# A change to a kernel

A Trainium2 kernel in raw Bass. Each change is traced through the code before it is run; then its result is given, and at the end why.

## The inputs

From the reference program:

~~~python
D_MODEL = 1024
BATCH = 1
SEQ = 512
DEPTH = 1
DEC_BATCH = 8
DEC_SEQ = 4
PAST_LEN = 2048
PAGE_SIZE = 128
HEAD_DIM = 64
HEADS_PER_GROUP = 8
DIL_GROUPS = ((128, 1), (512, 4), (2048, 16))
N_DIL = len(DIL_GROUPS)
N_ATTN_HEADS = N_DIL * HEADS_PER_GROUP
ATTN_WIDTH = N_ATTN_HEADS * HEAD_DIM
ATTN_OUT = HEADS_PER_GROUP * HEAD_DIM
ROT_DIM = HEAD_DIM // 4
ROPE_THETA = 500000.0
QUERY_BLOCK = 128
CONV_WIDTH = D_MODEL
CONV_K = 3
N_EXPERT_GROUPS = 4
EXPERTS_PER_GROUP = 4
TOP_K_IN_GROUP = 2
D_EXPERT = 512
RMS_EPS = 1e-6
IN_COLS = 3 * CONV_WIDTH + 3 * ATTN_WIDTH + 2 * D_MODEL
kernel_name = 'hybrid_conv_dilattn_hmoe_step'
~~~

The reference program's inputs, by name, type and shape:

~~~text
x_prompt: float32 [1, 512, 1024]
x_sample: float32 [8, 4, 1024]
cache_k1: float32 [1, 8, 128, 8, 64]
cache_v1: float32 [1, 8, 128, 8, 64]
cache_k2: float32 [1, 8, 512, 8, 64]
cache_v2: float32 [1, 8, 512, 8, 64]
cache_k3: float32 [1, 8, 2048, 8, 64]
cache_v3: float32 [1, 8, 2048, 8, 64]
state_conv: float32 [1, 8, 2, 1024]
c_prompt: float32 [1, 1024]
c_sample: float32 [8, 1024]
norm1_g: float32 [1, 1024]
norm2_g: float32 [1, 1024]
normf_g: float32 [1024]
w_ada: float32 [1, 1024, 6144]
b_ada: float32 [1, 6144]
w_in: float32 [1, 1024, 9728]
conv_w: float32 [1, 3, 1024]
w_conv_out: float32 [1, 1024, 1024]
w_attn_out: float32 [1, 512, 1024]
w_o: float32 [1, 1024, 1024]
w_rg: float32 [1, 1024, 4]
b_rg: float32 [1, 4]
w_re: float32 [1, 1024, 16]
b_re: float32 [1, 16]
w1: float32 [1, 4, 4, 1024, 512]
w3: float32 [1, 4, 4, 1024, 512]
w2: float32 [1, 4, 4, 512, 1024]
~~~

## The kernel

This version passes the check below. Parts that the changes do not touch are left out, as marked.

~~~python
from contextlib import ExitStack
import concourse.bass as bass
from concourse import mybir
F32 = mybir.dt.float32
F32R = mybir.dt.float32r
BF16 = mybir.dt.bfloat16
U16 = mybir.dt.uint16
I32 = mybir.dt.int32
ALU = mybir.AluOpType
ACT = mybir.ActivationFunctionType
AX = mybir.AxisListType
P = 128
D = 1024
KC = D // P
SEQ = 512
DEC_B, DEC_T = 8, 4
NS = DEC_B * DEC_T
NT = SEQ + NS
HALF = NT // 2
TILES = SEQ // P
HD = 64
HEADS = 8
GROUPS = 3
AC = HEADS * HD // P
WINDOWS = (128, 512, 2048)
SCALE = HD ** -0.5
EPS = 1e-6
NEG = -3.0e38
NE, DE = 16, 512
# ... lines 30 to 41 left out
C_P = 4 * KC
D_P = KC
A0, C0 = B_P, B_P + A_P
D0 = C0 + C_P
N_P = D0 + D_P
RING = 4
# ... lines 48 to 57 stand in the diff
UNITS = TILES
# ... lines 59 to 68 stand in the diff
    prompt_kv = ((k1_p, v1_p), (k2_p, v2_p), (k3_p, v3_p))
# ... lines 70 to 74 left out
    class Region:
        def __init__(self, at):
            self.at = at
        def __call__(self, name, shape, dt=F32):
            n = 2 if dt in (BF16, U16) else 4
            for s in shape[1:]:
                n *= s
            t = nc.alloc_sbuf_tensor_at(name, shape, dt, offset=self.at)
            self.at += -(-n // 32) * 32
            assert self.at <= top, (name, self.at, top)
            return t
    keep = Region(base)
    ident = keep("ident", [P, P])
    small = keep("small", [P, 96])
# ... lines 89 to 95 stand in the diff
    last2 = keep("last2", [P, KC, 2 + 2 * DEC_B])
    stat = keep("stat", [P, 8])
    rstd = keep("rstd", [P, 8])
# ... lines 99 to 101 left out
    adar = Region(yb_at)("adar", [P, RING, 2, BLOCK])
    yb = keep("yb", [P, KC, NT])
# ... lines 104 to 109 stand in the diff
    c_region = keep.at
    QB = keep("QB", [P, GROUPS, AC, DEC_B, NS])
# ... lines 112 to 139 left out
    nb = r("nb", [P, 2])
# ... lines 141 to 175 left out
    ybHi = Region(toks_at)("ybHi", [P, KC, NT], F32R)
    ybLo = Region(yb_at)("ybLo", [P, KC, NT], F32R)
# ... lines 178 to 189 stand in the diff
    h2_at = r.at
    mixHi = r("mixHi", [P, KC, NT], F32R)
    bcp = r("bcp", [P, KC, P])
    bcs = r("bcs", [P, KC, NS])
    op = r("op", [P, 2, NT])
# ... lines 195 to 232 stand in the diff
    xgT = r("xgT", [P, 2, KC, TS])
# ... lines 234 to 240 left out
    r = Region(h2_at)
    e2Hi = r("e2Hi", [P, FC, D], F32R)
# ... lines 243 to 251 stand in the diff
    yb2 = r("yb2", [P, TILES + 1, D])
    junk3 = r("junk3", [P, D])
    psum = nc.alloc_psum_tensor("psum", [P, 8, 512], F32)
# ... lines 255 to 265 left out
    w1_v = w1[0].rearrange("g e (k p) f -> (g e) p k f", p=P)
    w3_v = w3[0].rearrange("g e (k p) f -> (g e) p k f", p=P)
    w2_v = w2[0].rearrange("g e (k p) f -> (g e) p k f", p=P)
    xp_v = x_prompt[0].rearrange("(n b a) d -> a b n d", b=4, a=TILES)
    yp_v = y_prompt[0].rearrange("(n b a) d -> a b n d", b=4, a=TILES)
    xall_v = x_prompt[0].rearrange("(n b a) d -> b n a d", b=4, a=TILES)
    xs_v = x_sample.rearrange("b q d -> (b q) d")
    ys_v = y_sample.rearrange("b q d -> (b q) d")
    def ada_source(nb, j):
        return wada[:, 2 * j:2 * j + 2, BLOCK * nb:BLOCK * nb + BLOCK]
# ... lines 276 to 294 left out
    SHIFTS = []
# ... lines 296 to 306 left out
        src = caches[0][kv][0, :, DEC_T:].rearrange("b r h d -> b (r h d)")
# ... lines 308 to 348 left out
        c, r_ = divmod(G - SLOTS_B, SLOTS_B)
# ... lines 350 to 353 left out
    with ExitStack() as ctx:
        def sem(name):
            return ctx.enter_context(nc.semaphore(name))
# ... lines 357 to 359 left out
        ada_in = [sem(f"ada_in{k}") for k in range(4)]
# ... lines 361 to 367 left out
        ada_pe = sem("ada_pe")
        ada_ev = sem("ada_ev")
        mrow_done = sem("mrow_done")
        mT_pe = sem("mT_pe")
        sq_done = sem("sq_done")
        ms_done = sem("ms_done")
        sqrt_done = sem("sqrt_done")
# ... lines 375 to 383 left out
        grp = sem("grp")
        bank_free = [sem("bank_free0"), sem("bank_free1")]
# ... lines 386 to 434 left out
        g_lo = sem("g_lo")
        xr_in = sem("xr_in")
        late_in = sem("late_in")
        op_done = sem("op_done")
        opT_pe = sem("opT_pe")
        x2_half = sem("x2_half")
        x2_done = sem("x2_done")
        op_half = sem("op_half")
# ... lines 443 to 455 stand in the diff
        pos_pe = sem("pos_pe")
# ... lines 457 to 462 left out
        e1_in = [sem("e1_in0"), sem("e1_in1")]
        e3_in = [sem("e3_in0"), sem("e3_in1")]
        e2_in = [sem("e2_in0"), sem("e2_in1")]
# ... lines 466 to 505 left out
        def _(sp):
# ... lines 507 to 542 left out
            for m in range(RING, C0):
# ... lines 544 to 546 left out
                if m == RING:
                    sp.wait_ge(ada_pe, len(ADA_FIRST))
# ... lines 549 to 556 stand in the diff
                if m < SHIFTS_AB + RING:
                    dst, src = SHIFTS[m - RING]
                    sp.dma_start(dst, src).then_inc(shift_out, 16)
# ... lines 560 to 583 left out
            with sp.Fori(0, KC - 1) as f:
                for j in range(RING):
                    shift_v3(bass.ds(f, 1), j)
                    sp.wait_ge(lo_done, 4 * f + (C0 + j + 1))
                    src, dst = branch_source(j, bass.ds(f * P + P, P))
                    sp.dma_start(dst, src).then_inc(raw_in[j], 16)
            for m in range(D0, N_P):
# ... lines 591 to 629 stand in the diff
            sp.dma_start(xg[:, 0, :], x_rows[2 * TS:3 * TS, :]).then_inc(xg_in[0], 16)
            with sp.Fori(1, pairs) as jp:
                for q in range(2):
                    e = sp.value_load(tab[0:1, bass.ds(2 * jp + q, 1)], min_val=0, max_val=NE - 1)
                    sp.wait_ge(a_pe, 2 * jp + (q - 1))
                    sp.dma_start(e1[:, q], w1_v[bass.ds(e, 1)].rearrange("e p k f -> (e p) k f")).then_inc(e1_in[q], 16)
# ... lines 636 to 656 left out
        def _(pe):
# ... lines 658 to 666 left out
            def modulation(bank, ring):
                for kk in range(2):
                    for j in range(RING):
                        mm = pe.matmul(psum[NS * j:NS * j + NS, bank, :], cT[:, 2 * j + kk, :], ring[:, j, kk, :],
                                       start=(kk == 0), stop=(kk == 1))
                mm.then_inc(ada_pe, 1)
# ... lines 673 to 698 left out
            for i in range(1, 4):
# ... lines 700 to 712 stand in the diff
                mm.then_inc(grp, 1)
# ... lines 714 to 889 left out
            def mixed_T(f):
                pe.wait_ge(op_done, f + 1)
                if f >= 1:
                    pe.wait_ge(x2_half, f)
                    pe.wait_ge(x2_done, f)
# ... lines 895 to 908 stand in the diff
                    src, rows_n = (bcp, P) if f % 2 else (bcs, NS)
                    for k in range(KC):
# ... lines 911 to 956 stand in the diff
                for s in range(tt + 1):
                    kk = P if s < TILES else NS
                    pe.matmul(psum[0:n, 5, 16 * tt:16 * tt + 16], (ones_b if s < tt else tri_b)[0:kk, 0:n],
                              chosen[0:kk, s, :], start=(s == 0), stop=(s == tt))
            for s in range(TILES + 1):
                kk = P if s < TILES else NS
# ... lines 963 to 976 stand in the diff
            pe.sem_inc(ye_pe, 4)
            pe.sem_inc(xgT_pe, 1)
            def rows_T(slot):
                for k in range(KC):
# ... lines 981 to 987 stand in the diff
                for q in range(2):
# ... lines 989 to 1015 left out
        def _(act):
# ... lines 1017 to 1145 left out
            with act.Fori(0, KC) as f:
                for j in range(RING):
                    split_hi(None, (j + LEAD) % RING, 16 * f + 16 * ((C0 + j + LEAD) // RING + 1), 8 * f + 2 * (C0 + j))
                    for t in range(2):
                        act.wait_ge(grp, 8 * f + (2 * (C0 + j) + t + 1))
# ... lines 1151 to 1153 left out
                            act.wait_ge(g_m1, 2 * f + (t + 3))
# ... lines 1155 to 1180 stand in the diff
            act.activation(rs1[:, 0], rs1[:, 11], ACT.Exp).then_inc(rt_act, 1)
# ... lines 1182 to 1225 left out
        def _(dve):
            local = [0]
            def own(ins):
                local[0] += 1
                ins.then_inc(dve_local, 1)
                dve.wait_ge(dve_local, local[0])
# ... lines 1232 to 1495 left out
            with dve.Fori(0, KC) as f:
                for j in range(RING):
                    split_lo((j + LEAD) % RING, 4 * f + (C0 + j + LEAD + 1))
                    for t in range(2):
# ... lines 1500 to 1502 left out
                        if j == 3:
# ... lines 1504 to 1512 left out
                            dve.tensor_scalar(hi, gmx[:, t, :], 1.0, None, ALU.mult).then_inc(g_hi, 1)
                            dve.wait_ge(g_hi, 2 * f + (t + 1))
                            dve.tensor_tensor(mixLo[:, bass.ds(f, 1), cols].rearrange("p k n -> p (k n)"),
                                              gmx[:, t, :], hi.bitcast(F32), ALU.subtract).then_inc(g_lo, 1)
            own(dve.tensor_scalar(A2[:, :, :], modT[:, 4 * KC:5 * KC, :], 1.0, None, ALU.add))
            own(dve.tensor_tensor(A2[:, :, :], A2[:, :, :], small[:, 56:64].unsqueeze(2).to_broadcast([P, KC, 9]),
# ... lines 1519 to 1525 stand in the diff
                cols = slice(P * f, P * f + P)
                dve.tensor_tensor(x2[:, 0:TILES, cols], psum[:, 2 + f % 2, :].rearrange("p (a n) -> p a n", n=P),
# ... lines 1528 to 1533 stand in the diff
                f = m - D0
# ... lines 1535 to 1537 left out
                for t in range(2):
                    dve.wait_ge(grp, 2 * m + t + 1)
# ... lines 1540 to 1542 left out
                    if t == 1:
                        ins.then_inc(op_half, 1)
                        ins = dve.tensor_tensor(op[:, f % 2, SEQ:NT].rearrange("p (b q) -> p b q", q=DEC_T),
# ... lines 1546 to 1557 stand in the diff
                        dve.tensor_copy(bcp[:, :, :], prm[:, :, 0:1].to_broadcast([P, KC, P])).then_inc(bc_done, 1)
                    else:
# ... lines 1560 to 1606 stand in the diff
            first_best(lg[:, :, 0:4], 0, 3, 2, 3, 4)
# ... lines 1608 to 1618 left out
            for r_ in range(2):
                own(dve.tensor_tensor(onehot[:, r_].rearrange("p t (g e) -> p t g e", g=4),
# ... lines 1621 to 1633 stand in the diff
            own(dve.scalar_tensor_tensor(onehot[:, 3], before, float(TS), ends[:, 5].unsqueeze(1).to_broadcast([P, 5, NE]),
                                         ALU.is_ge, ALU.mult))
            own(dve.tensor_tensor(onehot[:, 3], onehot[:, 3], cst[:, 80:80 + NE].unsqueeze(1).to_broadcast([P, 5, NE]),
# ... lines 1637 to 1646 stand in the diff
            own(dve.tensor_reduce(eidf[:, 0:TABLE], cmpt[:, :, :], AX.X, ALU.add))
# ... lines 1648 to 1653 left out
            own(dve.tensor_reduce(eidf[:, 47:48], eidf[:, 32:32 + more], AX.X, ALU.add))
# ... lines 1655 to 1666 stand in the diff
            dve.wait_ge(rt_act, 2)
# ... lines 1668 to 1674 left out
            def rows_T_copy(slot):
                dve.tensor_copy(xgT[:, slot, 0:4, :].rearrange("p k n -> p (k n)"), psum[:, 0, 0:4 * TS])\
                   .then_inc(xgT_ev, 1)
                dve.tensor_copy(xgT[:, slot, 4:8, :].rearrange("p k n -> p (k n)"), psum[:, 1, 0:4 * TS])\
# ... lines 1679 to 1690 stand in the diff
                        cols = slice(512 * n, 512 * n + 512)
                        dve.wait_ge(hi_done, 4 * jp + (N_P + 2 * q + n + 1))
# ... lines 1693 to 1704 left out
                    dve.tensor_tensor(hidLo[:, q].rearrange("p f n -> p (f n)"), h_q, hi.bitcast(F32),
                                      ALU.subtract).then_inc(g_lo, 1)
                    dve.wait_ge(xgT_pe, 2 * jp + (q + 3))
                    rows_T_copy(1 - q)
# ... lines 1709 to 1715 stand in the diff
                if tt <= TILES:
# ... lines 1717 to 1722 left out
                if tt:
                    dve.wait_ge(f_sq, a + 1)
                    dve.tensor_scalar(stat[0:m, a:a + 1], stat[0:m, a:a + 1], 1.0 / D, EPS, ALU.mult, ALU.add)\
                       .then_inc(ms_done, 1)
# ... lines 1727 to 1733 stand in the diff
        @block.gpsimd
        def _(pool):
            pool.memset(zrow[:, :], 0.0).then_inc(zrow_done, 1)
            pool.wait_ge(ada_pe, len(ADA_FIRST))
# ... lines 1738 to 1793 left out
            for g in range(GROUPS):
                for kv, src in enumerate((kn_rows, vn_rows)):
                    dst = sample_kv[g][kv][0, :, WINDOWS[g] - DEC_T:].rearrange("b q h d -> b (q h d)")
                    pool.dma_start(dst, src[g].rearrange("(b q) n -> b (q n)", q=DEC_T)).then_inc(tail_out, 16)
            pool.wait_ge(lt_ev, 2)
            pool.dma_start(conv_p[0, 0], ltok[0:2, :]).then_inc(conv_out, 16)
            pool.dma_start(conv_s[0].rearrange("b r c -> (b r) c"), ltok[2:18, :]).then_inc(conv_out, 16)
# ... lines 1801 to 1810 stand in the diff
            pairs = pool.value_load(tab[0:1, TABLE:TABLE + 1], min_val=NE // 2, max_val=MAX_PAIRS)
# ... lines 1812 to 1814 left out
            for tt in range(TILES + 1):
                n = P if tt < TILES else NS
                for r_, dst in enumerate((ya, yb2)):
# ... lines 1818 to 1824 stand in the diff
                pool.tensor_tensor(x2[0:n, tt, :], x2[0:n, tt, :], tokt[0:n, 0, :], ALU.mult).then_inc(f_y, 1)
# ... lines 1826 to 1833 left out
def _constants():
# ... lines 1835 to 1868 left out
        own = (new // DEC_T)[None, :] == 4 * half + j[:, None]
# ... lines 1870 to 1876 left out
    small[:, 32:32 + TABLE] = np.arange(TABLE) - NE
# ... lines 1878 to 1889 stand in the diff
    import numpy as _np
# ... lines 1891 to 1904 left out
~~~

## The check

Each version is built for the chip and then run in the instruction-level simulator with its race detector on. The run must end, and the outputs must be finite and agree with the reference within bounds. A version can fail by a data race, a semaphore race, a deadlock, NaN or inf, wrong values, a read of memory that it has not written, or a refusal by the build. The simulator fills memory that was never written with NaN and refuses most reads of bytes that still belong to an earlier tile. The race detector takes semaphore waits and drains, with what follows from them, as order. Queue order serves between TensorE's matmuls and transposes, except in the row-tile case below; on another engine it does not order a compute instruction's write after an earlier compute instruction's read, whatever the distance. It also counts as data races, when nothing orders them, two engines on one PSUM bank and 32-partition quadrant, reads included; two matmuls from different row tiles of one tiling mode into one bank and quadrant; and two Pool instructions in which different Q7 cores both read or both write the same 16 partitions, the cores being counted from each operand's start partition. A wait on an engine's compute instruction covers its earlier compute instructions. Most reads of SBUF or PSUM bytes last written under another tensor's name are refused, padding included.

## Change 1, to the kernel above

~~~diff
--- before.py
+++ after.py
@@ -48,10 +48,8 @@
 LEAD = 3
 BLOCK = 512
 ADA_FIRST = (0, 2, 1, 3)
-ADA_MID = (4, 5, 6, 7, 8, 9)
-ADA_LAST = (10, 11)
-ADA_LEAD = 2
-ADA_AT = {5 * i + 3: nb for i, nb in enumerate(ADA_MID)}
+ADA_MID = (4, 5, 6, 7, 8, 9, 10, 11)
+ADA_AT = {4 * i + 3: nb for i, nb in enumerate(ADA_MID)}
 SLOTS_B = 2 * 9
 UNIT_SLOTS = 4
 DEC_G0 = 2 * 46
@@ -59,10 +57,12 @@
 KEYS_P = SEQ + 2 * P
 KEYS_S = 2 * SEQ + P + GROUPS * NS
 ROT = 8
+XA_AT = {3: (0,), 4: (1,), 5: (2, 3), 6: (4, 5), 7: (6,)}
+XA_BANK = (7, 5, 6, 0, 1, 7, 5, 6)
 def _build(nc, x_prompt, x_sample, cache_k1, cache_v1, cache_k2, cache_v2, cache_k3, cache_v3,
            state_conv, c_prompt, c_sample, norm1_g, norm2_g, normf_g, w_ada, b_ada, w_in, conv_w,
            w_conv_out, w_attn_out, w_o, w_rg, b_rg, w_re, b_re, w1, w3, w2,
-           k_ident, k_tri, k_sel, k_small, k_ropec, k_ropes, k_maskp, k_masks,
+           k_ident, k_tri, k_small, k_ropec, k_ropes, k_maskp, k_masks,
            y_prompt, y_sample, k1_p, v1_p, k2_p, v2_p, k3_p, v3_p, conv_p,
            k1_s, v1_s, k2_s, v2_s, k3_s, v3_s, conv_s):
     caches = ((cache_k1, cache_v1), (cache_k2, cache_v2), (cache_k3, cache_v3))
@@ -89,7 +89,7 @@
     fold = keep("fold", [P, 32])
     cT = keep("cT", [P, KC, 32])
     stT = keep("stT", [P, KC, 2 * DEC_B])
-    modT = keep("modT", [P, 5 * KC, 9])
+    modT = keep("modT", [P, 6 * KC, 9])
     mrow = keep("mrow", [P, BLOCK])
     A1 = keep("A1", [P, KC, 9])
     A2 = keep("A2", [P, KC, 9])
@@ -104,6 +104,7 @@
     hHi = keep("hHi", [P, KC, NT], F32R)
     hraw = Region(keep.at)("hraw", [P, KC, NT])
     hLo = keep("hLo", [P, KC, NT], F32R)
+    wraw_at = keep.at
     wraw = keep("wraw", [P, RING, KC, P])
     whi = keep("whi", [P, RING, KC, P], F32R)
     wlo = keep("wlo", [P, RING, KC, P], F32R)
@@ -178,12 +179,13 @@
     r = Region(c_region)
     mixLo = r("mixLo", [P, KC, NT], F32R)
     x2_at = r.at
+    oHi = r("oHi", [P, AC, NT], F32R)
+    oLo = r("oLo", [P, AC, NT], F32R)
+    assert r.at >= x2_at + TILES * D * 4
     gyc = r("gyc", [P, 2, HALF])
     gsg = r("gsg", [P, 2, HALF])
     gm1 = r("gm1", [P, 2, HALF])
     gmx = r("gmx", [P, 2, HALF])
-    oHi = r("oHi", [P, AC, NT], F32R)
-    oLo = r("oLo", [P, AC, NT], F32R)
     r = Region(x2_at)
     x2 = r("x2", [P, TILES + 1, D])
     tokt = r("tokt", [P, 3, D])
@@ -195,38 +197,40 @@
     assert r.at <= toks_at
     r = Region(toks_at)
     toks = r("toks", [NS, 3, D])
-    wr = r("wr", [P, KC, 20])
+    wr = r("wr", [P, KC, 32])
     tri = r("tri", [P, P])
     tri_b = r("tri_b", [P, P], BF16)
     ones_b = r("ones_b", [P, P], BF16)
     br = r("br", [P, 20])
     cst = r("cst", [P, 96])
-    sel = r("sel", [P, P + NS])
     sqp = r("sqp", [P, TILES + 1, KC])
-    sqj_at = r.at
     sqj = r("sqj", [P, TILES + 1, P], BF16)
-    lgT = Region(sqj_at)("lgT", [20, 2, P])
+    slotf = r("slotf", [P, 2, 5])
+    sloti = r("sloti", [P, 2, 5], I32)
+    cw = r("cw", [P, 2, 5])
+    shx = r("shx", [P, P + NS])
+    brb = r("brb", [P, 2, 20])
     r = Region(h2_at)
     h2 = r("h2", [P, TILES + 1, D])
     lg_at = r.at
     lg = r("lg", [P, 5, 20])
-    rt = r("rt", [P, 24, 5, 4])
+    rt = r("rt", [P, 14, 5, 4])
     rs1 = r("rs1", [P, 12, 5])
     onehot = r("onehot", [P, 4, 5, NE])
     chosen = r("chosen", [P, 5, NE], BF16)
     cmp6 = r("cmp6", [P, NE, COUNT_STEPS])
     ends = r("ends", [P, 7, NE])
+    upto = Region(r.at)("upto", [P, NE, NE])
     cmpt = r("cmpt", [1, TABLE, NE])
     eidf = r("eidf", [1, TABLE + 16])
     tab = r("tab", [1, TABLE + 4], I32)
-    slotf = r("slotf", [P, 2, 5])
-    sloti = r("sloti", [P, 2, 5], I32)
-    cw = r("cw", [P, 2, 5])
     assert r.at <= toks_at
     r = Region(oT_at)
-    e1 = r("e1", [P, 2, KC, DE])
-    e3 = r("e3", [P, 2, KC, DE])
+    e13 = r("e13", [P, 2, 2, KC, DE])
+    e1, e3 = e13[:, :, 0], e13[:, :, 1]
     e2_at = r.at
+    xa = Region(wraw_at - (TILES + 1) * D * 4)("xa", [P, TILES + 1, D])
+    lgr = Region(wraw_at)("lgr", [P, NT])
     e2 = r("e2", [P, 2, FC, D])
     h2T_at = r.at
     xg = r("xg", [TS, 2, D])
@@ -243,9 +247,7 @@
     hidHi = r("hidHi", [P, FC, TS], F32R)
     assert r.at <= lg_at
     r = Region(h2T_at)
-    h2T = r("h2T", [P, 2, KC, P])
-    gate2 = r("gate2", [P, D])
-    adar2 = r("adar2", [P, RING, 2, BLOCK])
+    xaT = r("xaT", [P, KC, NT])
     assert r.at <= x2_at
     r = Region(oT_at)
     ya = r("ya", [P, TILES + 1, D])
@@ -443,13 +445,18 @@
         bc_done = sem("bc_done")
         bcT_pe = sem("bcT_pe")
         bcT_ev = sem("bcT_ev")
+        wr_pad = sem("wr_pad")
         ss2_done = sem("ss2_done")
         h2_done = sem("h2_done")
-        h2T_pe = sem("h2T_pe")
-        h2T_ev = sem("h2T_ev")
+        xa_done = sem("xa_done")
+        xaT_pe = sem("xaT_pe")
+        xaT_act = sem("xaT_act")
+        xaT_dve = sem("xaT_dve")
+        shw_pe = sem("shw_pe")
+        shw_ev = sem("shw_ev")
+        lr_pe = sem("lr_pe")
+        lr_ev = sem("lr_ev")
         lg_pe = sem("lg_pe")
-        lgT_ev = sem("lgT_ev")
-        lgT_pe = sem("lgT_pe")
         rt_dve = sem("rt_dve")
         rt_act = sem("rt_act")
         oh_done = sem("oh_done")
@@ -549,8 +556,9 @@
                     for j in range(RING):
                         sp.dma_start(adar[:, j], ada_source(ADA_MID[0], j)).then_inc(ada_in[0], 16)
                 for j in range(RING):
-                    if ADA_AT.get(m - ADA_LEAD - j, ADA_MID[0]) != ADA_MID[0]:
-                        nb = ADA_AT[m - ADA_LEAD - j]
+                    lead = 3 + (j + 1) // 2
+                    if ADA_AT.get(m - lead, ADA_MID[0]) != ADA_MID[0]:
+                        nb = ADA_AT[m - lead]
                         if j == 0:
                             sp.wait_ge(ada_pe, nb)
                         sp.dma_start(adar[:, j], ada_source(nb, j)).then_inc(ada_in[0], 16)
@@ -591,39 +599,35 @@
                 sp.wait_ge(lo_done, m - RING + 1)
                 sp.dma_start(wraw[:, m % RING], piece_source(m)).then_inc(raw_in[m % RING], 16)
                 if m == D0 + RING - 1:
+                    sp.wait_ge(grp, 2 * (D0 - 1))
+                    for a in (0, 2):
+                        for b in range(4):
+                            sp.dma_start(x2[32 * b:32 * b + 32, a:a + 2, :], xall_v[b][:, a:a + 2, :]).then_inc(xr_in, 16)
+                if m == N_P - 2:
                     sp.wait_ge(grp, 2 * D0)
                     sp.wait_ge(g_lo, 2 * KC)
-                    for a in range(TILES):
-                        for b in range(4):
-                            sp.dma_start(x2[32 * b:32 * b + 32, a, :], xp_v[a, b]).then_inc(xr_in, 16)
                     sp.dma_start(x2[0:NS, TILES, :], xs_v).then_inc(xr_in, 16)
+                    sp.wait_ge(wr_pad, 1)
+                    sp.dma_start(wr[:, :, 0:4], w_rg[0].rearrange("(k p) n -> p k n", p=P)).then_inc(late_in, 16)
+                    sp.dma_start(wr[:, :, 4:20], w_re[0].rearrange("(k p) n -> p k n", p=P)).then_inc(late_in, 16)
             sp.dma_start(tri[:, :], k_tri).then_inc(late_in, 16)
             sp.dma_start(cst[:, :], k_small).then_inc(late_in, 16)
-            sp.dma_start(sel[:, :], k_sel).then_inc(late_in, 16)
-            sp.dma_start(wr[:, :, 0:4], w_rg[0].rearrange("(k p) n -> p k n", p=P)).then_inc(late_in, 16)
-            sp.dma_start(wr[:, :, 4:20], w_re[0].rearrange("(k p) n -> p k n", p=P)).then_inc(late_in, 16)
             sp.dma_start(br[:, 0:4], b_rg.to_broadcast([P, 4])).then_inc(late_in, 16)
             sp.dma_start(br[:, 4:20], b_re.to_broadcast([P, 16])).then_inc(late_in, 16)
             sp.dma_start(e1[:, 0], w1_v[0]).then_inc(e1_in[0], 16)
             sp.dma_start(e3[:, 0], w3_v[0]).then_inc(e3_in[0], 16)
-            sp.dma_start(e1[:, 1], w1_v[1]).then_inc(e1_in[1], 16)
             for j in range(RING):
                 shift_v3(slice(KC - 1, KC), j)
             sp.wait_ge(grp, 2 * N_P)
-            sp.dma_start(gate2[0:NS, :], b_ada[0:1, 5 * D:6 * D].to_broadcast([NS, D])).then_inc(late_in, 16)
-            for j in range(RING):
-                sp.dma_start(adar2[:, j], ada_source(ADA_LAST[0], j)).then_inc(ada_in[0], 16)
             sp.dma_start(e2[:, 0], w2_v[0]).then_inc(e2_in[0], 16)
+            sp.dma_start(e2[:, 1], w2_v[1]).then_inc(e2_in[1], 16)
+            sp.wait_ge(h2_done, TILES + 1)
+            sp.dma_start(e1[:, 1], w1_v[1]).then_inc(e1_in[1], 16)
             sp.dma_start(e3[:, 1], w3_v[1]).then_inc(e3_in[1], 16)
-            sp.dma_start(e2[:, 1], w2_v[1]).then_inc(e2_in[1], 16)
-            sp.wait_ge(ada_pe, ADA_LAST[0] + 1)
-            for j in range(RING):
-                sp.dma_start(adar2[:, j], ada_source(ADA_LAST[1], j)).then_inc(ada_in[0], 16)
+            sp.dma_start(tokt[:, 0, :], normf_g.rearrange("(a n) -> a n", a=1).to_broadcast([P, D])).then_inc(late_in, 16)
             sp.wait_ge(disp_out, 160)
             sp.dma_start(xg[:, 0, :], x_rows[0:TS, :]).then_inc(xg_in[0], 16)
             sp.dma_start(xg[:, 1, :], x_rows[TS:2 * TS, :]).then_inc(xg_in[1], 16)
-            sp.wait_ge(h2_done, TILES + 1)
-            sp.dma_start(tokt[:, 0, :], normf_g.rearrange("(a n) -> a n", a=1).to_broadcast([P, D])).then_inc(late_in, 16)
             sp.wait_ge(tab_done, 1)
             pairs = sp.value_load(tab[0:1, TABLE:TABLE + 1], min_val=NE // 2, max_val=MAX_PAIRS)
             sp.wait_ge(xgT_pe, 2)
@@ -700,13 +704,15 @@
                 first_modulation(i)
             pe.wait_ge(xT_ev[0], TILES + 1)
             pe.wait_ge(xT_ev[1], TILES + 1)
-            def project(m, slot, xhi, xlo, t, k_n=KC, free=None, fresh=False):
+            def project(m, slot, xhi, xlo, t, k_n=KC, free=None, fresh=False, mixed=False):
                 if free is not None:
                     pe.wait_ge(bank_free[t], free)
                 cols = slice(HALF * t, HALF * t + HALF)
                 for k in range(k_n):
                     if fresh:
                         pe.wait_ge(hlo_done, k + 1)
+                    if mixed:
+                        pe.wait_ge(g_lo, 2 * k + t + 1)
                     for n, (w, x) in enumerate(((whi, xhi), (wlo, xhi), (whi, xlo))):
                         mm = pe.matmul(psum[:, t, 0:HALF], w[:, slot, k, :], x[:, k, cols],
                                        start=(k == 0 and n == 0), stop=(k == k_n - 1 and n == 2))
@@ -895,14 +901,24 @@
                 for a in range(TILES):
                     pe.transpose(psum[:, 2 + f % 2, P * a:P * a + P], op[:, f % 2, P * a:P * a + P], ident[:, :])
                 pe.transpose(psum[0:NS, 4, 0:P], op[:, f % 2, SEQ:NT], ident[:, :]).then_inc(opT_pe, 1)
+            def rows_shift(f):
+                if f == 5:
+                    pe.wait_ge(late_in, 96)
+                    for kk in range(2):
+                        for j in range(RING):
+                            mm = pe.matmul(psum[NS * j:NS * j + NS, 7, 0:9], wr[:, 4 * kk + j, :],
+                                           modT[:, 3 * KC + 4 * kk + j, :], start=(kk == 0), stop=(kk == 1))
+                    mm.then_inc(shw_pe, 1)
+                if f == 6:
+                    pe.wait_ge(shw_ev, 2)
+                    pe.matmul(psum[:, 7, 32:52], shx[:, 0:P], fold[:, 0:20], start=True, stop=True)
+                    pe.matmul(psum[0:NS, 7, 64:84], shx[:, P:P + NS], fold[:, 0:20], start=True, stop=True)\
+                        .then_inc(shw_pe, 1)
             for m in range(D0, N_P):
                 pe.wait_ge(lo_done, m + 1)
-                if m == D0:
-                    pe.wait_ge(g_lo, 2 * KC)
-                for t in range(2):
-                    project(m, m % RING, mixHi, mixLo, t, free=m)
                 f = m - D0
-                if 1 <= f < 5:
+                project(m, m % RING, mixHi, mixLo, 0, free=m, mixed=(m == D0))
+                if 1 <= f < 7:
                     pe.wait_ge(bc_done, f)
                     if f >= 2:
                         pe.wait_ge(bcT_ev, f - 1)
@@ -911,46 +927,54 @@
                         mm = pe.transpose(psum[0:rows_n, 5 + k // 4, P * (k % 4):P * (k % 4) + P], src[:, k, :],
                                           ident[:, :])
                     mm.then_inc(bcT_pe, 1)
+                rows_shift(f)
                 if f >= 1:
                     mixed_T(f - 1)
+                project(m, m % RING, mixHi, mixLo, 1, free=m, mixed=(m == D0))
+            def channels_T(k):
+                pe.wait_ge(xa_done, k + 1)
+                bank = XA_BANK[k]
+                if k == 0:
+                    pe.wait_ge(shw_ev, 4)
+                elif k < 3:
+                    pe.wait_ge(bcT_ev, 6)
+                elif k < 5:
+                    pe.wait_ge(bank_free[bank], N_P)
+                else:
+                    pe.wait_ge(xaT_act, k - 4)
+                for a in range(TILES):
+                    mm = pe.transpose(psum[:, bank, P * a:P * a + P], xa[:, a, P * k:P * k + P], ident[:, :])
+                mm.then_inc(xaT_pe, 1)
+            channels_T(0)
+            channels_T(1)
             mixed_T(KC - 1)
-            def router(tt):
-                n = P if tt < TILES else NS
-                pe.wait_ge(h2T_ev, tt + 1)
-                if tt >= 2:
-                    pe.wait_ge(lgT_ev, tt - 1)
-                for k in range(KC):
-                    mm = pe.matmul(psum[0:20, 5 + tt % 2, 0:n], wr[:, k, :], h2T[:, tt % 2, k, 0:n],
-                                   start=(k == 0), stop=(k == KC - 1))
-                mm.then_inc(lg_pe, 1)
-            def router_T(tt):
-                n = P if tt < TILES else NS
-                pe.wait_ge(lgT_ev, tt + 1)
-                pe.transpose(psum[0:n, 4, 32 * tt:32 * tt + 20], lgT[:, tt % 2, 0:n], ident[0:20, 0:20])\
-                    .then_inc(lgT_pe, 1)
+            for k in range(2, KC):
+                channels_T(k)
             pe.wait_ge(x2_half, KC)
             pe.wait_ge(x2_done, KC)
-            pe.wait_ge(late_in, 128)
+            for k in range(KC):
+                mm = pe.transpose(psum[:, 4, NS * k:NS * k + NS], xa[0:NS, TILES, P * k:P * k + P], ident[0:NS, 0:NS])
+            mm.then_inc(xaT_pe, 1)
+            def router(kk, bank, at, cols):
+                for j in range(RING):
+                    k = 4 * kk + j
+                    mm = pe.matmul(psum[NS * j:NS * j + NS, bank, at:at + cols.stop - cols.start], wr[:, k, :],
+                                   xaT[:, k, cols], start=(kk == 0), stop=(kk == 1))
+                return mm
+            pe.wait_ge(xaT_act, 4)
+            router(0, 3, 0, slice(0, SEQ))
+            pe.wait_ge(xaT_act, 6)
+            pe.wait_ge(xaT_dve, 2)
+            router(1, 3, 0, slice(0, SEQ)).then_inc(lr_pe, 1)
+            pe.wait_ge(xaT_dve, 3)
+            router(0, 4, 256, slice(SEQ, NT))
+            router(1, 4, 256, slice(SEQ, NT)).then_inc(lr_pe, 1)
             for tt in range(TILES + 1):
                 n = P if tt < TILES else NS
-                pe.wait_ge(h2_done, tt + 1)
-                if tt >= 2:
-                    pe.wait_ge(h2T_ev, tt - 1)
-                for k in range(KC):
-                    mm = pe.transpose(psum[:, 2 * (tt % 2) + k // 4, P * (k % 4):P * (k % 4) + n],
-                                      h2[0:n, tt, P * k:P * k + P], ident[0:n, 0:n])
-                mm.then_inc(h2T_pe, 1)
-                if tt >= 1:
-                    router(tt - 1)
-                if tt >= 2:
-                    router_T(tt - 2)
-            router(TILES)
-            router_T(TILES - 1)
-            router_T(TILES)
-            def last_gate_rows(nb):
-                pe.wait_ge(ada_in[0], 64 * (nb - 2))
-                modulation(2 + nb - ADA_LAST[0], adar2)
-            last_gate_rows(ADA_LAST[0])
+                pe.wait_ge(lr_ev, 1 if tt < TILES else 2)
+                mm = pe.matmul(psum[0:n, 2, 32 * tt:32 * tt + 20], lgr[:, P * tt:P * tt + n], fold[:, 0:20],
+                               start=True, stop=True)
+            mm.then_inc(lg_pe, 1)
             pe.wait_ge(oh_done, 1)
             for tt in range(TILES + 1):
                 n = P if tt < TILES else NS
@@ -963,14 +987,6 @@
                 mm = pe.matmul(psum[:, 6, 0:16], ones_b[0:kk, :], chosen[0:kk, s, :],
                                start=(s == 0), stop=(s == TILES))
             mm.then_inc(pos_pe, 1)
-            last_gate_rows(ADA_LAST[1])
-            pe.wait_ge(mrow_done, len(ADA_FIRST) + 3)
-            def last_gate():
-                for banks, cols, rows_n in (((6, 7), slice(0, P), P), ((3, 5), slice(P, P + NS), NS)):
-                    for n in range(2):
-                        mm = pe.matmul(psum[0:rows_n, banks[n], :], sel[:, cols], gate2[:, 512 * n:512 * n + 512],
-                                       start=True, stop=True)
-                    mm.then_inc(bcT_pe, 1)
             pe.wait_ge(tab_done, 1)
             pairs = pe.value_load(tab[0:1, TABLE:TABLE + 1], min_val=NE // 2, max_val=MAX_PAIRS)
             pe.sem_inc(ab_pe, 2)
@@ -981,7 +997,6 @@
                     mm = pe.transpose(psum[:, k // 4, TS * (k % 4):TS * (k % 4) + TS],
                                       xg[:, slot, P * k:P * k + P], ident[0:TS, 0:TS])
                 mm.then_inc(xgT_pe, 1)
-            last_gate()
             pe.wait_ge(xg_in[0], 16)
             rows_T(0)
             with pe.Fori(0, pairs) as jp:
@@ -1155,26 +1170,33 @@
                         act.activation((gsg if j % 2 else gyc)[:, t, :], psum[:, t, 0:HALF],
                                        ACT.Sigmoid if j % 2 else ACT.Copy).then_inc(bank_free[t], 1)
             split_hi_at(D0 + LEAD)
+            def channels(k):
+                act.wait_ge(xaT_pe, k + 1)
+                act.activation(xaT[:, k, 0:SEQ], psum[:, XA_BANK[k], :], ACT.Copy).then_inc(xaT_act, 1)
             for f in range(KC):
                 if D0 + LEAD + 1 + f < N_P:
                     split_hi_at(D0 + LEAD + 1 + f)
+                if f == KC - 1:
+                    act.activation(rstd[:, TILES + 1:8], stat[:, TILES + 1:8], ACT.Sqrt).then_inc(sqrt_done, 1)
+                    for k in range(4):
+                        channels(k)
                 act.wait_ge(x2_half, f + 1)
                 act.wait_ge(x2_done, f + 1)
                 if f:
                     act.wait_ge(ss2_done, (TILES + 1) * f)
-                for tt in range(TILES + 1):
+                for tt in range(TILES + 1 if f < KC - 1 else 3):
                     n = P if tt < TILES else NS
                     act.activation(sqj[0:n, tt, :], x2[0:n, tt, P * f:P * f + P], ACT.Square,
                                    accum_out=sqp[0:n, tt, f:f + 1]).then_inc(ss2_done, 1)
+            channels(5)
+            channels(7)
             act.wait_ge(ms_done, 2)
+            act.wait_ge(sqrt_done, 2)
             act.activation(rstd[:, :], stat[:, :], ACT.Sqrt).then_inc(sqrt_done, 1)
-            for tt in range(TILES + 1):
-                n = P if tt < TILES else NS
-                act.wait_ge(h2T_pe, tt + 1)
-                if tt >= 2:
-                    act.wait_ge(lg_pe, tt - 1)
-                src = psum[:, 2 * (tt % 2):2 * (tt % 2) + 2, :].rearrange("p b (k n) -> p (b k) n", n=P)
-                act.activation(h2T[:, tt % 2, :, 0:n], src[:, :, 0:n], ACT.Copy).then_inc(h2T_ev, 1)
+            act.wait_ge(lr_pe, 1)
+            act.activation(lgr[:, 0:SEQ], psum[:, 3, :], ACT.Copy).then_inc(lr_ev, 1)
+            act.wait_ge(lr_pe, 2)
+            act.activation(lgr[:, SEQ:NT], psum[:, 4, 256:256 + NS], ACT.Copy).then_inc(lr_ev, 1)
             act.wait_ge(rt_dve, 1)
             act.activation(rt[:, 1], rt[:, 0], ACT.Exp).then_inc(rt_act, 1)
             act.wait_ge(rt_dve, 2)
@@ -1519,7 +1541,7 @@
                                   ALU.mult))
             def residual(f):
                 if f == 0:
-                    dve.wait_ge(xr_in, 16 * (4 * TILES + 1))
+                    dve.wait_ge(xr_in, 16 * 9)
                 dve.wait_ge(opT_pe, f + 1)
                 if f == 0:
                     own(dve.memset(sqp[:, :, :], 1.0))
@@ -1528,6 +1550,14 @@
                                   x2[:, 0:TILES, cols], ALU.add).then_inc(x2_half, 1)
                 dve.tensor_tensor(x2[0:NS, TILES, cols], psum[0:NS, 4, 0:P], x2[0:NS, TILES, cols], ALU.add)\
                    .then_inc(x2_done, 1)
+            def scaled(f):
+                cols = slice(P * f, P * f + P)
+                dve.wait_ge(x2_half, f + 1)
+                dve.wait_ge(x2_done, f + 1)
+                dve.tensor_tensor(xa[:, 0:TILES, cols], x2[:, 0:TILES, cols],
+                                  tokt[:, 0, cols].unsqueeze(1).to_broadcast([P, TILES, P]), ALU.mult)
+                dve.tensor_tensor(xa[0:NS, TILES, cols], x2[0:NS, TILES, cols], toks[:, 0, cols], ALU.mult)\
+                   .then_inc(xa_done, 1)
             for m in range(D0, N_P):
                 if m + LEAD < N_P:
                     split_lo((m + LEAD) % RING, m + LEAD + 1)
@@ -1546,12 +1576,19 @@
                                                 psum[:, t, n:HALF].rearrange("p (b q) -> p b q", q=DEC_T),
                                                 gate[:, 1:9].unsqueeze(2).to_broadcast([P, DEC_B, DEC_T]), ALU.mult)
                     ins.then_inc(bank_free[t], 1)
+                    if t == 0:
+                        if f == 0:
+                            dve.memset(wr[:, :, 20:32], 0.0).then_inc(wr_pad, 1)
+                        if f >= 1:
+                            residual(f - 1)
+                        for n in XA_AT.get(f, ()):
+                            scaled(n)
                 dve.wait_ge(bank_free[0], m + 1)
                 dve.wait_ge(bank_free[1], m + 1)
                 dve.wait_ge(op_half, f + 1)
                 dve.sem_inc(op_done, 1)
-                if f < 4:
-                    prm = (A2[:, :, :], modT[:, 3 * KC:4 * KC, :])[f // 2]
+                if f < 6:
+                    prm = (A2[:, :, :], modT[:, 3 * KC:4 * KC, :], modT[:, 5 * KC:6 * KC, :])[f // 2]
                     if f >= 2:
                         dve.wait_ge(bcT_pe, f - 1)
                     if f % 2 == 0:
@@ -1560,47 +1597,64 @@
                         dve.tensor_copy(bcs[:, :, :].rearrange("p k (b q) -> p k b q", q=DEC_T),
                                         prm[:, :, 1:9].unsqueeze(3).to_broadcast([P, KC, DEC_B, DEC_T]))\
                            .then_inc(bc_done, 1)
-                if 1 <= f < 5:
+                if 1 <= f < 7:
                     dve.wait_ge(bcT_pe, f)
                     rows_n = P if f % 2 else NS
                     dve.tensor_copy((tokt if f % 2 else toks)[:, (f - 1) // 2, :],
                                     psum[0:rows_n, 5:7, :].rearrange("p b n -> p (b n)")).then_inc(bcT_ev, 1)
-                if f >= 1:
-                    residual(f - 1)
+                    dve.wait_ge(bcT_ev, f)
+                if f == 5:
+                    dve.wait_ge(shw_pe, 1)
+                    dve.tensor_copy(shx[:, 0:P], psum[:, 7, 0:1].to_broadcast([P, P])).then_inc(shw_ev, 1)
+                    dve.tensor_copy(shx[:, P:P + NS].rearrange("p (b q) -> p b q", q=DEC_T),
+                                    psum[:, 7, 1:9].unsqueeze(2).to_broadcast([P, DEC_B, DEC_T])).then_inc(shw_ev, 1)
+                if f == 6:
+                    dve.wait_ge(late_in, 96)
+                    dve.wait_ge(shw_pe, 2)
+                    dve.tensor_tensor(brb[:, 0], psum[:, 7, 32:52], br[:, :], ALU.add).then_inc(shw_ev, 1)
+                    dve.tensor_tensor(brb[0:NS, 1], psum[0:NS, 7, 64:84], br[0:NS, :], ALU.add).then_inc(shw_ev, 1)
             residual(KC - 1)
+            scaled(KC - 1)
+            for n, k in enumerate((4, 6)):
+                dve.wait_ge(xaT_pe, k + 1)
+                dve.tensor_copy(xaT[:, k, 0:SEQ], psum[:, XA_BANK[k], :]).then_inc(xaT_dve, 1)
+            dve.wait_ge(xaT_pe, KC + 1)
+            dve.tensor_copy(xaT[:, :, SEQ:NT], psum[:, 4, 0:NS * KC].rearrange("p (k n) -> p k n", n=NS))\
+               .then_inc(xaT_dve, 1)
+            dve.wait_ge(ss2_done, (TILES + 1) * (KC - 1) + 3)
+            last = slice(P * (KC - 1), P * KC)
+            for tt in range(3, TILES + 1):
+                n = P if tt < TILES else NS
+                own(dve.tensor_tensor_reduce(out=sqj[0:n, tt, :], in0=x2[0:n, tt, last], in1=x2[0:n, tt, last], scale=1.0,
+                                             scalar=0.0, op0=ALU.mult, op1=ALU.add, accum_out=sqp[0:n, tt, KC - 1:KC]))
+            own(dve.tensor_reduce(stat[:, 0:TILES + 1], sqp[:, :, :], AX.X, ALU.add))
+            dve.tensor_scalar(stat[:, :], stat[:, :], 1.0 / D, EPS, ALU.mult, ALU.add).then_inc(ms_done, 1)
             own(dve.memset(ones_b[:, :], 1.0))
             own(dve.memset(lg[:, :, :], 0.0))
-            dve.wait_ge(late_in, 128)
             own(dve.tensor_copy(tri_b[:, :], tri[:, :]))
-            dve.wait_ge(ss2_done, (TILES + 1) * KC)
-            own(dve.tensor_reduce(stat[:, 0:TILES + 1], sqp[:, :, :], AX.X, ALU.add))
-            dve.tensor_scalar(stat[:, :], stat[:, :], 1.0 / D, EPS, ALU.mult, ALU.add).then_inc(ms_done, 1)
-            dve.wait_ge(sqrt_done, 2)
+            own(dve.tensor_tensor(upto[:, :, :], cst[:, 80:80 + NE].unsqueeze(2).to_broadcast([P, NE, NE]),
+                                  cst[:, 80:80 + NE].unsqueeze(1).to_broadcast([P, NE, NE]), ALU.is_ge))
+            dve.wait_ge(sqrt_done, 3)
             own(dve.reciprocal(rstd[:, :], rstd[:, :]))
-            for tt in range(TILES + 1):
+            def normed(tt):
                 n = P if tt < TILES else NS
-                tab_ = tokt if tt < TILES else toks
-                own(dve.scalar_tensor_tensor(h2[0:n, tt, :], x2[0:n, tt, :], rstd[0:n, tt:tt + 1], tab_[0:n, 0, :],
-                                             ALU.mult, ALU.mult))
-                dve.tensor_tensor(h2[0:n, tt, :], h2[0:n, tt, :], tab_[0:n, 1, :], ALU.add).then_inc(h2_done, 1)
-            for tt in range(TILES + 1):
-                n = P if tt < TILES else NS
-                dve.wait_ge(lg_pe, tt + 1)
-                if tt >= 2:
-                    dve.wait_ge(lgT_pe, tt - 1)
-                dve.tensor_copy(lgT[:, tt % 2, 0:n], psum[0:20, 5 + tt % 2, 0:n]).then_inc(lgT_ev, 1)
-            dve.wait_ge(lgT_pe, TILES + 1)
+                dve.scalar_tensor_tensor(h2[0:n, tt, :], xa[0:n, tt, :], rstd[0:n, tt:tt + 1],
+                                         (tokt if tt < TILES else toks)[0:n, 1, :], ALU.mult, ALU.add).then_inc(h2_done, 1)
+            normed(0)
+            dve.wait_ge(lg_pe, 1)
             own(dve.tensor_tensor(lg[:, 0:TILES, :],
-                                  psum[:, 4, 0:32 * TILES].rearrange("p (t n) -> p t n", n=32)[:, :, 0:20],
-                                  br[:, :].unsqueeze(1).to_broadcast([P, TILES, 20]), ALU.add))
-            own(dve.tensor_tensor(lg[0:NS, TILES, :], psum[0:NS, 4, 32 * TILES:32 * TILES + 20], br[0:NS, :], ALU.add))
+                                  psum[:, 2, 0:32 * TILES].rearrange("p (t n) -> p t n", n=32)[:, :, 0:20],
+                                  rstd[:, 0:TILES].unsqueeze(2).to_broadcast([P, TILES, 20]), ALU.mult))
+            own(dve.tensor_tensor(lg[:, 0:TILES, :], lg[:, 0:TILES, :],
+                                  brb[:, 0].unsqueeze(1).to_broadcast([P, TILES, 20]), ALU.add))
+            own(dve.scalar_tensor_tensor(lg[0:NS, TILES, :], psum[0:NS, 2, 32 * TILES:32 * TILES + 20],
+                                         rstd[0:NS, TILES:TILES + 1], brb[0:NS, 1], ALU.mult, ALU.add))
             tok4 = [P, 5, 4]
             rev = cst[:, 0:4].unsqueeze(1).to_broadcast(tok4)
             def first_best(values, diff, best, mark, pick, key):
                 own(dve.tensor_reduce(rs1[:, best], values, AX.X, ALU.max))
                 own(dve.tensor_tensor(rt[:, diff], values, rs1[:, best].unsqueeze(2).to_broadcast(tok4), ALU.subtract))
-                own(dve.tensor_scalar(rt[:, mark], rt[:, diff], 0.0, None, ALU.is_equal))
-                own(dve.tensor_tensor(rt[:, mark], rt[:, mark], rev, ALU.mult))
+                own(dve.scalar_tensor_tensor(rt[:, mark], rt[:, diff], 0.0, rev, ALU.is_equal, ALU.mult))
                 own(dve.tensor_reduce(rs1[:, key], rt[:, mark], AX.X, ALU.max))
                 own(dve.tensor_tensor(rt[:, pick], rt[:, mark], rs1[:, key].unsqueeze(2).to_broadcast(tok4),
                                       ALU.is_equal))
@@ -1621,13 +1675,14 @@
                                       rt[:, 3].unsqueeze(3).to_broadcast(tok16),
                                       rt[:, 8 if r_ == 0 else 13].unsqueeze(2).to_broadcast(tok16), ALU.mult))
             dve.tensor_tensor(chosen[:, :, :], onehot[:, 0], onehot[:, 1], ALU.add).then_inc(oh_done, 1)
+            normed(1)
             dve.wait_ge(pos_pe, 1)
             own(dve.tensor_tensor(cmp6[:, :, :], psum[:, 6, 0:16].unsqueeze(2).to_broadcast([P, NE, COUNT_STEPS]),
                                   cst[:, 8:8 + COUNT_STEPS].unsqueeze(1).to_broadcast([P, NE, COUNT_STEPS]), ALU.is_gt))
             own(dve.tensor_reduce(ends[:, 0], cmp6[:, :, :], AX.X, ALU.add))
-            for n, sh in enumerate((1, 2, 4, 8)):
-                own(dve.tensor_copy(ends[:, n + 1, 0:sh], ends[:, n, 0:sh]))
-                own(dve.tensor_tensor(ends[:, n + 1, sh:NE], ends[:, n, sh:NE], ends[:, n, 0:NE - sh], ALU.add))
+            own(dve.tensor_tensor(upto[:, :, :], upto[:, :, :], ends[:, 0].unsqueeze(1).to_broadcast([P, NE, NE]),
+                                  ALU.mult))
+            own(dve.tensor_reduce(ends[:, 4], upto[:, :, :], AX.X, ALU.add))
             own(dve.tensor_tensor(ends[:, 5], ends[:, 4], ends[:, 0], ALU.subtract))
             own(dve.tensor_tensor(ends[:, 5], ends[:, 5], cst[:, 64:64 + NE], ALU.add))
             before = psum[:, 5, 0:80].rearrange("p (t n) -> p t n", n=16)
@@ -1637,10 +1692,12 @@
                                   ALU.add))
             own(dve.scalar_tensor_tensor(onehot[:, 3], onehot[:, 3], float(TS), before, ALU.mult, ALU.add))
             for r_ in range(2):
-                own(dve.tensor_tensor(onehot[:, 2], onehot[:, r_], onehot[:, 3], ALU.mult))
-                own(dve.tensor_reduce(slotf[:, r_], onehot[:, 2], AX.X, ALU.add))
-                own(dve.tensor_copy(sloti[:, r_], slotf[:, r_]))
+                own(dve.tensor_tensor(onehot[:, r_], onehot[:, r_], onehot[:, 3], ALU.mult))
+            own(dve.tensor_reduce(slotf[:, :, :], onehot[:, 0:2], AX.X, ALU.add))
+            own(dve.tensor_copy(sloti[:, :, :], slotf[:, :, :]))
             dve.sem_inc(slot_done, 1)
+            for tt in range(2, TILES + 1):
+                normed(tt)
             shape = [1, TABLE, NE]
             own(dve.tensor_tensor(cmpt[:, :, :], ends[0:1, 4].unsqueeze(1).to_broadcast(shape),
                                   cst[0:1, 32:32 + TABLE].unsqueeze(2).to_broadcast(shape), ALU.is_le))
@@ -1655,12 +1712,6 @@
             own(dve.tensor_scalar(eidf[:, 47:48], eidf[:, 47:48], float(NE // 2), None, ALU.add))
             own(dve.tensor_copy(tab[:, TABLE:TABLE + 1], eidf[:, 47:48]))
             dve.sem_inc(tab_done, 1)
-            dve.wait_ge(ada_pe, 12)
-            dve.wait_ge(late_in, 128)
-            rows4 = psum[:, 2:4, :].rearrange("p b n -> p (b n)")
-            dve.tensor_tensor(gate2[0:NS, :], rows4[0:NS, :], gate2[0:NS, :], ALU.add).then_inc(mrow_done, 1)
-            dve.tensor_copy(gate2[NS:2 * NS, :], rows4[NS:2 * NS, :]).then_inc(mrow_done, 1)
-            dve.tensor_copy(gate2[2 * NS:P, :], rows4[2 * NS:P, :]).then_inc(mrow_done, 1)
             dve.wait_ge(rt_act, 1)
             own(dve.tensor_reduce(rs1[:, 5], rt[:, 1], AX.X, ALU.add))
             own(dve.reciprocal(rs1[:, 6], rs1[:, 5]))
@@ -1679,12 +1730,7 @@
                    .then_inc(xgT_ev, 1)
             dve.wait_ge(xgT_pe, 2)
             rows_T_copy(0)
-            dve.wait_ge(bcT_pe, 5)
-            dve.tensor_copy(tokt[:, 2, :], psum[:, 6:8, :].rearrange("p b n -> p (b n)")).then_inc(bcT_ev, 1)
-            dve.wait_ge(bcT_pe, 6)
-            for n, bank in enumerate((3, 5)):
-                dve.tensor_copy(toks[:, 2, 512 * n:512 * n + 512], psum[0:NS, bank, :]).then_inc(bcT_ev, 1)
-            dve.wait_ge(bcT_ev, 7)
+            dve.wait_ge(bcT_ev, 6)
             with dve.Fori(0, pairs) as jp:
                 for q in range(2):
                     for n in range(2):
@@ -1709,7 +1755,7 @@
                     dve.wait_ge(ye_pe, 4 * jp + (2 * q + 6))
                     dve.wait_ge(ye_out[q], 16 * jp + 16)
                     dve.tensor_copy(yev[:, q, 512:1024], psum[0:TS, 7, :]).then_inc(ye_ev1, 1)
-            dve.wait_ge(late_in, 144)
+            dve.wait_ge(late_in, 112)
             for tt in range(TILES + 2):
                 a = tt - 1
                 m = P if a < TILES else NS
@@ -1727,7 +1773,7 @@
                 if tt <= TILES:
                     own(dve.tensor_tensor(ya[0:n, tt], ya[0:n, tt], tab_[0:n, 2, :], ALU.mult))
                 if tt:
-                    dve.wait_ge(sqrt_done, a + 3)
+                    dve.wait_ge(sqrt_done, a + 4)
                     dve.reciprocal(rstd[0:m, a:a + 1], rstd[0:m, a:a + 1]).then_inc(rec_done, 1)
                 if tt <= TILES:
                     dve.tensor_tensor(x2[0:n, tt, :], x2[0:n, tt, :], ya[0:n, tt], ALU.add).then_inc(f_mix, 1)
@@ -1801,10 +1847,10 @@
             pool.wait_ge(conv_out, 32)
             pool.wait_ge(xz_out, 16 * ZERO_N)
             pool.wait_ge(slot_done, 1)
-            pool.wait_ge(h2_done, TILES + 1)
             for r_ in range(2):
                 for tt in range(TILES + 1):
                     n = P if tt < TILES else NS
+                    pool.wait_ge(h2_done, tt + 1)
                     pool.indirect_dma_start(x_rows, bass.IndirectOffsetOnAxis(sloti[0:n, r_, tt:tt + 1], 0),
                                             h2[0:n, tt, :], None).then_inc(disp_out, 16)
             pool.wait_ge(tab_done, 1)
@@ -1818,7 +1864,7 @@
                     pool.indirect_dma_start(dst[0:n, tt], None, y_rows,
                                             bass.IndirectOffsetOnAxis(sloti[0:n, r_, tt:tt + 1], 0))\
                         .then_inc(yg_in[tt], 16)
-            pool.wait_ge(late_in, 144)
+            pool.wait_ge(late_in, 112)
             for tt in range(TILES + 1):
                 n = P if tt < TILES else NS
                 pool.wait_ge(xn_done, TILES + 2 + tt)
@@ -1878,12 +1924,8 @@
     small[:, 64:64 + NE] = NE - 1 - np.arange(NE)
     small[:, 80:80 + NE] = np.arange(NE)
     bf = lambda a: (np.ascontiguousarray(a).view(np.uint32) >> 16).astype(np.uint16)
-    sel = np.zeros((P, P + NS), np.float32)
-    for j in range(RING):
-        sel[NS * j, 0:P] = 1
-        sel[NS * j + 1 + np.arange(NS) // DEC_T, P + np.arange(NS)] = 1
     return {
-        "k_ident": np.eye(P, dtype=np.float32), "k_tri": np.triu(np.ones((P, P), np.float32), 1), "k_sel": sel,
+        "k_ident": np.eye(P, dtype=np.float32), "k_tri": np.triu(np.ones((P, P), np.float32), 1),
         "k_small": small, "k_ropec": ropec, "k_ropes": ropes, "k_maskp": bf(maskp), "k_masks": bf(masks),
     }
 def kernel(**inputs):
~~~

### Trace

1. Hunks in order.
- ADA_MID takes blocks 10 and 11; ADA_AT becomes 3, 7, ..., 31. XA_AT and XA_BANK are new, and k_sel goes.
- modT grows to 48 rows.
- oHi/oLo move to x2_at, ahead of gyc.
- toks region: wr is 32 wide, with slotf, sloti, cw, shx, brb added and sel, lgT gone. rt shrinks to 14; upto shares cmpt's place.
- e13 joins e1/e3; xa ends at wraw_at, lgr starts there, xaT sits at h2T_at.
- Semaphores: wr_pad, xa_done, xaT_*, shw_*, lr_*.
- SP: ada leads, x2 loads, late loads, e1/e2/e3 order.
- PE: mixed waits, rows_shift, channels_T, new router, last_gate removed.
- ACT: early Sqrt, channels, lgr copies.
- DVE: residual moved, scaled, shift rows, normed, prefix sums.
- Pool waits and late_in totals.

2. ADA loading. For nb=5 (step 7), j=0 loads at SP m=10, j=1,2 at m=11, j=3 at m=12. SP at m=10 waits for `lo_done` 7, which DVE gives around step 3, and for `ada_pe` 5, which PE gives at step 3. Nothing there needs piece 10, so no cycle. For nb=11 the last load is at m=36, below C0 if B is 36 pieces and A is 24. yb shares adar's bytes; its writers, and the bank and eviction slots of the modulation, are in left-out lines. The old last-gate wait `64 * (nb - 2)` fits one ring-0 block from ADA_FIRST plus the later ones.

3. Space. toks region: toks 12288, wr 1024, tri 512, tri_b and ones_b 512, br 96, cst 384, sqp 160, sqj 1280, slotf/sloti/cw 192, shx 640, brb 160, in all 17248. ybHi, at the same base, takes 17408, so it fits. keep grows by 288; toks_at and oT_at are left out.

4. Does x2 overwrite oHi/oLo while PE reads them? Rows 0 to 3 take 16384 bytes, inside oHi+oLo = 17408. SP waits for `grp` 2*(D0-1), which covers every piece to D0-2. Only the last piece of a four-branch round follows; ACT treats j odd as Sigmoid, so it is a gate rather than the attention product. Row 4 also waits for `grp` 2*D0 and `g_lo` 16. Closed. Where oHi is first written against attention buffers cannot be seen.

5. xr_in: two values of a times four b, plus xs, is 9, matching `16 * 9`. DVE needs it at f=1; SP's xs load needs only lo_done D0+3, grp 2*D0 and g_lo 16, and the wr loads behind it also wr_pad. DVE gives wr_pad at f=0 after grp 2*D0+1, so ybHi is no longer read. No cycle.

6. late_in: wr twice, tri, cst, br twice is 96; normf makes 112. Both waits agree. wr columns 20:32 are memset before the loads, and PE's wait for 96 covers that through SP.

7. Order within f. PE: project 0, broadcast transposes, rows_shift, mixed_T(f-1), project 1. DVE: t=0, residual(f-1), scaled, t=1, broadcasts. residual(f-1) needs opT_pe f, which PE gives before project 1. mixed_T(f-1) needs op_done f and x2_half f-1, both from DVE's step f-1. At f=5 shw_pe 1 precedes DVE's two shw_ev; at f=6 PE waits for 2, then DVE makes 4. bc_done reaches 6 and PE uses f=1..6. Slots (f-1)//2 give A2, shift, gate. Closed.

8. xa. `scaled(0)` runs at f=3 and needs toks[:,0], copied at f=2 with `dve.wait_ge(bcT_ev, f)`. The xa bytes are hLo plus 3072 of hHi, last read at m=D0-1. The calls run 0; 1; 2,3; 4,5; 6; 7, so xa_done counts channels in order. DVE later reads xa in normed: its wait for xaT_pe 9 follows PE's wait for xa_done 8, so the Vector read-after-write has a semaphore path.

9. Banks of channels_T: 7 after shw_ev 4; 5 and 6 after bcT_ev 6; 0 and 1 after bank_free N_P; then 7, 5, 6 after xaT_act 1, 2, 3, which are ACT's channels 0, 1, 2. Every reuse has its reader finished. ACT runs channels 0 to 3 before the f=7 squares. Does PE wait on those squares? mixed_T(7) needs only op_done 8 and x2 counts 7, and channels_T(7) needs scaled(7) from DVE. No cycle.

10. Router. `router(0...)` writes bank 3 in four column quadrants with start; k=4..7 add. Each quadrant has its own zero region by the Trainium skill's PSUM page. Bank 3 was last read by residual(7), covered by x2_half 8. Samples: bank 4 columns 0:256 are read by DVE before `xaT_dve` 3, then 256:288 is written. xaT_act 6 and xaT_dve 2 cover channels 4 to 7. lgr's products with fold sum the four quadrants into bank 2, provided fold is the stacked identity its modulation role suggests. Padded rows are zeros.

11. Does the early Sqrt race? It reads stat[5:8] and writes rstd[5:8]. DVE rewrites all of stat after `ss2_done` 38, whose squares follow the Sqrt on ACT, so the wait covers it. sqrt_done is then 2, the full one 3, the final loop a+4. Closed. The squares of tiles 3 and 4 in channel 7 go to DVE after ACT's f=6 writes; the accumulator is fp32, the plain output bf16.

12. Overlays. If oT takes 8704 bytes just before yb (the old assert then has 512 to spare), e13 q=0 ends 7680 bytes before xa and e2 starts 4608 past wraw_at, beyond lgr's 2176. That placement is inferred. e1[:,1] and e3[:,1] cover xa and lgr but wait for h2_done 5, after all their readers. xaT overlaps wlo and mixLo; its writers wait for transposes after the last project. xg waits for disp_out 160.

13. Values. Logits are rstd*(x·A2)W + shift·W + b, equal algebraically. upto gives e>=j times counts, an inclusive prefix sum. onehot is overwritten only after chosen is made; the reduce to [P,2,5] has matching shapes. Printed rt indices stop at 13. The old gate2 bias was added separately; small has 56 columns before norm2's, room for 48 of b_ada plus 8, though its load is unseen.

14. Removed last_gate waits: PE's FFN banks are covered by xaT_act 6, xaT_dve 3, lr_ev 2 and tab_done. tokt[:,2] is ready by bcT_ev 6.

15. No fault follows from the printed lines. The riskiest new access is xa over hHi/hLo with e1/e3 slot 1 behind it, closed by `sp.wait_ge(h2_done, TILES + 1)`. Remaining doubt lies in the moved oHi, the denser ADA slots and the inferred placement. The forecast is a pass.

Verdict before the run: it passes the check (chance of passing: 75 in 100).

### Result

The version passed the check. It also gave the right result on a Trainium2 chip.

## Why change 1 passed

A near version read memory that it had not written, or went out of bounds:

~~~text
RuntimeError: Attempt to read data for sbuf tensor xa_159 (id: 116) accessed memory that's potentially conflicting with
  - lgr_160 (line 82, 
~~~

From that version to this one:

~~~diff
--- before.py
+++ after.py
@@ -105,4 +105,5 @@
     hraw = Region(keep.at)("hraw", [P, KC, NT])
     hLo = keep("hLo", [P, KC, NT], F32R)
+    wraw_at = keep.at
     wraw = keep("wraw", [P, RING, KC, P])
     whi = keep("whi", [P, RING, KC, P], F32R)
@@ -229,6 +230,6 @@
     e1, e3 = e13[:, :, 0], e13[:, :, 1]
     e2_at = r.at
-    xa = Region(e2_at - (TILES + 1) * D * 4)("xa", [P, TILES + 1, D])
-    lgr = Region(e2_at - NT * 4)("lgr", [P, NT])
+    xa = Region(wraw_at - (TILES + 1) * D * 4)("xa", [P, TILES + 1, D])
+    lgr = Region(wraw_at)("lgr", [P, NT])
     e2 = r("e2", [P, 2, FC, D])
     h2T_at = r.at
~~~

The easiest place to break is the pairing of `xa` with `lgr`. `xa` has five rows of 4096 bytes per partition, 20480 in all, and it lives on after the router: `normed` reads all 1024 columns of each row to build `h2`. ACT writes `lgr`, 544*4 = 2176 bytes, before the logits exist, while `normed` has still to read rows 1 to 4 of `xa`.

In this version `xa` is placed at `wraw_at - (TILES + 1) * D * 4` and so ends at `wraw_at`, exactly where `Region(wraw_at)("lgr", ...)` begins. They share no byte. `lgr` lies on `wraw`, whose last split precedes the last projection and so `lr_pe`.

The near version ended both tensors at `e2_at`. There `lgr` covered the last 2176 bytes of `xa`, columns 480 to 1023 of row 4. The message names a read of `xa` conflicting with `lgr`. The reader is `normed(4)`, the only read of those columns in the printed code that follows the `lgr` copies; the transposes of row 4 come before them. The rule is from the check: most reads of bytes last written under another tensor's name are refused.

The other overlay, `e1[:, 1]` and `e3[:, 1]` over `xa`, is held by `sp.wait_ge(h2_done, TILES + 1)`.

The trace in hindsight. The forecast was right. Step 12 came closest to the deciding point: it set `lgr`'s 2176 bytes against `e2` and `e1`/`e3` against both tensors. The disjointness of `xa` and `lgr` appears only as layout in step 1 ("xa ends at wraw_at, lgr starts there") and was never tested against the late `normed` reads. Step 15 named the `e1`/`e3` reuse as riskiest, which is real and closed, but is not what the near version broke. Step 2's piece counts, step 12's size of oT and step 10's reading of `fold` were guesses; steps 2, 3, 4 and 13 also leaned on left-out lines. The pass settles the doubts about the moved `oHi`, the denser modulation slots and the placement, for the check; the chip run gave the right result.

To carry over. When a change places two new tensors by hand on reused space, work out both byte ranges and compare them with each other up to the last read of each, not only with the older tensors beneath and the loads that follow.
